# A change to a kernel

A Trainium2 kernel in raw Bass. Each change is traced through the code before it is run; then its result is given, and at the end why.

## The inputs

From the reference program:

~~~python
D_MODEL = 1024
BATCH = 1
SEQ = 2048
DEPTH = 1
DEC_BATCH = 1
DEC_SEQ = 32
PAST_LEN = 1024
CHUNK = 64
PLE_DIM = 256
EPS = 1e-6
N_BRANCH = 3
A_HEAD_DIM = 64
A_HEADS = D_MODEL // 128
A_KV_HEADS = 2
A_WIDTH = A_HEADS * A_HEAD_DIM
A_KV_WIDTH = A_KV_HEADS * A_HEAD_DIM
IDX_HEADS = 4
IDX_DIM = 64
IDX_W_SCALE = (IDX_HEADS * IDX_DIM) ** -0.5
TOPK_MAX = 256
Q_BLOCK = 128
B_WIDTH = D_MODEL // 2
B_GROUPS = 4
B_CHUNK = 128
C_WIDTH = D_MODEL // 2
C_CONV = 31
SPLIT_WIDTHS = (A_WIDTH, A_KV_WIDTH, A_KV_WIDTH, IDX_HEADS * IDX_DIM, IDX_DIM, IDX_HEADS, A_WIDTH,
                2 * B_WIDTH, B_WIDTH, 2 * C_WIDTH, C_WIDTH, N_BRANCH * D_MODEL)
IN_COLS = sum(SPLIT_WIDTHS)
kernel_name = "hybrid_dsa_gmlp_conformer_stream_step"
_drawn_inputs = setup_inputs
def setup_inputs(seed: int = 0) -> dict:
    key = jax.random.key(seed)
    ks = jax.random.split(key, 32)
    f32 = jnp.float32
    def nrm(k, shape, scale):
        return jax.random.normal(k, shape, f32) * scale
    return {
        'x_prompt': nrm(ks[0], (BATCH, SEQ, D_MODEL), 1.0),
        'x_sample': nrm(ks[1], (DEC_BATCH, DEC_SEQ, D_MODEL), 1.0),
        'cache_k': nrm(ks[2], (DEPTH, DEC_BATCH, PAST_LEN, A_KV_HEADS, A_HEAD_DIM), 1.0),
        'cache_v': nrm(ks[3], (DEPTH, DEC_BATCH, PAST_LEN, A_KV_HEADS, A_HEAD_DIM), 1.0),
        'cache_idx_k': nrm(ks[4], (DEPTH, DEC_BATCH, PAST_LEN, IDX_DIM), 1.0),
        'state_conv': nrm(ks[5], (DEPTH, DEC_BATCH, C_CONV - 1, C_WIDTH), 0.5),
        'p_prompt': nrm(ks[6], (DEPTH, BATCH, SEQ, PLE_DIM), 1.0),
        'p_sample': nrm(ks[7], (DEPTH, DEC_BATCH, DEC_SEQ, PLE_DIM), 1.0),
        'norm_g': 1.0 + nrm(ks[8], (DEPTH, D_MODEL), 0.05),
        'w_in': nrm(ks[9], (DEPTH, D_MODEL, IN_COLS), D_MODEL ** -0.5),
        'gmlp_ln_g': 1.0 + nrm(ks[10], (DEPTH, B_WIDTH), 0.05),
        'gmlp_ln_b': nrm(ks[11], (DEPTH, B_WIDTH), 0.02),
        'gmlp_ws': nrm(ks[12], (DEPTH, B_GROUPS, B_CHUNK, B_CHUNK), B_CHUNK ** -0.5),
        'gmlp_bs': 1.0 + nrm(ks[13], (DEPTH, B_GROUPS, B_CHUNK), 0.05),
        'conv_w': nrm(ks[14], (DEPTH, C_CONV, C_WIDTH), C_CONV ** -0.5),
        'conv_b': nrm(ks[15], (DEPTH, C_WIDTH), 0.02),
        'conv_ln_g': 1.0 + nrm(ks[16], (DEPTH, C_WIDTH), 0.05),
        'conv_ln_b': nrm(ks[17], (DEPTH, C_WIDTH), 0.02),
        'w_branch_a': nrm(ks[18], (DEPTH, A_WIDTH, D_MODEL), A_WIDTH ** -0.5),
        'w_branch_b': nrm(ks[19], (DEPTH, B_WIDTH, D_MODEL), B_WIDTH ** -0.5),
        'w_branch_c': nrm(ks[20], (DEPTH, C_WIDTH, D_MODEL), C_WIDTH ** -0.5),
        'w_out': nrm(ks[21], (DEPTH, D_MODEL, D_MODEL), D_MODEL ** -0.5),
        'ple_norm_g': 1.0 + nrm(ks[22], (DEPTH, D_MODEL), 0.05),
        'w_ple_gate': nrm(ks[23], (DEPTH, D_MODEL, D_MODEL), D_MODEL ** -0.5),
        'w_ple': nrm(ks[24], (DEPTH, PLE_DIM, D_MODEL), PLE_DIM ** -0.5),
        'final_norm_g': 1.0 + nrm(ks[25], (D_MODEL,), 0.05),
    }
def setup_inputs(seed=0):
    import zlib
    import numpy as np
    out = dict(_drawn_inputs(seed))
    spreads = {}
    factors = {'gmlp_ln_b': 2.758,
     'gmlp_bs': 6.35,
     'conv_b': 8.0,
     'conv_ln_g': 5.398,
     'conv_ln_b': 26.67,
     'ple_norm_g': 23.915,
     'cache_k': 3.47}
    for name, (base, spread) in spreads.items():
        noise = np.random.default_rng([zlib.crc32(name.encode()), seed]).standard_normal(out[name].shape)
        drawn = base * np.exp(spread * noise) if base else spread * noise
        out[name] = __import__('jax').numpy.asarray(drawn.astype(out[name].dtype))
    for name, factor in factors.items():
        out[name] = (out[name] * factor).astype(out[name].dtype)
    return out
~~~

## The kernel

This version passes the check below. Parts that the changes do not touch are left out, as marked.

~~~python
from contextlib import ExitStack
import numpy as np
import concourse.bass as bass
import concourse.mybir as mybir
from concourse.alu_op_type import AluOpType as ALU
F32 = mybir.dt.float32
F32R = mybir.dt.float32r
BF16 = mybir.dt.bfloat16
I32 = mybir.dt.int32
I16 = mybir.dt.int16
U16 = mybir.dt.uint16
U8 = mybir.dt.uint8
ACT = mybir.ActivationFunctionType
AX = mybir.AxisListType
P = 128
D = 1024
KD = D // P
SEQ, DEC, PAST = 2048, 32, 1024
TILES = SEQ // P + 1
DT = TILES - 1
TOK = SEQ + DEC
SPAN = 416
EPS = 1e-6
# ... lines 24 to 42 left out
class Steps:
    def __init__(self, eng, sem):
        self.eng, self.sem, self.base, self.n = eng, sem, 0, 0
    def did(self, ins):
        ins.then_inc(self.sem, 1)
        self.n += 1
    def wait(self):
        self.eng.wait_ge(self.sem, self.base + self.n)
# ... lines 51 to 54 left out
    vec = steps.eng
# ... lines 56 to 58 left out
    for _ in range(3):
# ... lines 60 to 68 left out
class Sbuf:
    def __init__(self, nc, at):
        self.nc, self.at = nc, at
    def __call__(self, name, shape, dt=F32):
        size = {F32: 4, F32R: 4, I32: 4, BF16: 2, I16: 2, U16: 2, U8: 1}[dt]
        n = int(np.prod(shape[1:])) * size
        n = (n + 31) // 32 * 32
        t = self.nc.alloc_sbuf_tensor_at(name, shape, dt, offset=self.at)
        self.at += n
        assert self.at <= self.nc.sbuf_usable_end, (name, self.at)
        return t
def f32(ap):
    return ap.bitcast(F32)
def at(t, n=P):
# ... lines 83 to 87 left out
def doubled(eng, dst, src, sem):
    eng.dma_start(dst[0:HD], src).then_inc(sem, 16)
    eng.dma_start(dst[HD:P], src).then_inc(sem, 16)
def stage_constants(c):
    pos, chunk = c.pos, c.chunk
    made, step, scale_made = c.sem("c_made"), c.sem("c_step"), c.sem("c_scale_made")
# ... lines 94 to 99 left out
    def vector(vec):
# ... lines 101 to 104 left out
        steps.did_wait(vec.tensor_scalar(c.lim[:], chunk[:], 1.0, float(CHUNK), ALU.add, ALU.mult))
    c.wait_for_scale = lambda eng: eng.wait_ge(scale_made, HEADS)
    return Programs(gpsimd=gpsimd, vector=vector)
LEFT = CONV - 1
EXT = LEFT + SEQ + LEFT + DEC
CONVS = EXT - LEFT
DEC_AT = SEQ + LEFT
CW_SPAN = CONVS // 5
CONV_SPANS = [(a, CW_SPAN) for a in range(0, CONVS, CW_SPAN)]
# ... lines 114 to 124 left out
HELD = [(0, 2), (2, 5)]
# ... lines 126 to 155 left out
    before = sum(len(scores_in(i, x)) for i in range(FIRST_SCORE[0], j + 1) for x in range(len(SPANS)) if (i, x) < (j, b))
# ... lines 157 to 169 left out
    at = (j - CONV_FROM) * len(SPANS) + b
# ... lines 171 to 173 left out
    at = int(u * UNIT_SPANS)
# ... lines 175 to 180 left out
LOADED = [(9, 0), (4, 1), (12, 2), (5, 1), (13, 0), (6, 1), (14, 2), (7, 1), (15, 0), (DT, 1), (11, 2), (2, 1), (10, 0), (3, 1), (8, 2)]
# ... lines 182 to 190 left out
        self.fills, self.make, self.add = fills, make, add
def stage_select(c):
    nc, sb = c.nc, Sbuf(c.nc, c.after_convolve)
# ... lines 194 to 206 left out
    S = c.sem
# ... lines 208 to 214 left out
    turn = {t: [x for x, k in LOADED if k == slot[t]].index(t) for t, _ in LOADED}
    early = high[0][:].bitcast(F32)
    def edge(t):
        return t if t == DT else min(t, 3)
    def sync(sp, load_v):
        def load(t):
            n, k = keys_of(t), slot[t]
            if turn[t]:
                sp.wait_ge(stored[k], turn[t] * 16)
            sp.dma_start(key[k][:, 0:n], c.SC_dram[t, :, 0:n].bitcast(I32)).then_inc(full[k], 16)
        def store(t):
            n, k = keys_of(t), slot[t]
            sp.wait_ge(done[k], turn[t] + 1)
# ... lines 228 to 236 left out
        for t, _ in LOADED[:KEYS]:
            load(t)
        for t in range(2):
            sp.wait_ge(early_done, t + 1)
            sp.dma_start(c.ND_dram[t, :, 0:PIECE], early[:, t * PIECE:(t + 1) * PIECE]).then_inc(early_stored, 16)
# ... lines 242 to 257 left out
    def constants(pool):
        pool.iota(iota[:], pattern=[[1, PIECE]], base=0, channel_multiplier=0).then_inc(iota_made, 1)
        pool.memset(a_start[:], 0.5 - 2 ** 15).then_inc(a_set, 1)
        for n in a_sizes:
            pool.memset(a_full[n][:], float(n - 2 * TOPK + 1)).then_inc(a_set, 1)
    class Search:
# ... lines 264 to 271 left out
        def step(self):
            act, do, t, b = self.act, self.steps.did_wait, ACT_TILES[self.turn], self.bit
            n = keys_of(t)
            bias = a_bias[:] if b < 15 else a_start[:]
            if b == 15:
                act.wait_ge(a_set, 1 + len(a_sizes))
                act.wait_ge(ready, self.turn + 1)
# ... lines 279 to 283 left out
            else:
                act.activation(a_found[self.turn % 2][:], a_sign[:], ACT.Identity, scale=-0.5, bias=bias).then_inc(found, 1)
                self.turn, self.bit = self.turn + 1, 15
    def vector(vec):
        steps = Steps(vec, own_steps)
        do = steps.did_wait
        def search(src, junk, first):
            do(vec.tensor_scalar(cand[:], c.zero[:], float(first + 2 ** 15), None, ALU.add))
            for b in reversed(range(16)):
                do(vec.tensor_scalar(junk, src, cand[:], 0.0, ALU.is_ge, ALU.add, accum_out=cnt[:]))
                do(vec.tensor_scalar(g[:], cnt[:], float(TOPK), float(2 ** b), ALU.is_ge, ALU.mult))
                do(vec.tensor_scalar(cand[:], g[:], cand[:], -(2.0 ** (b - 1)) if b else -1.0, ALU.add, ALU.add))
        def prepare(t):
# ... lines 297 to 301 left out
            vec.wait_ge(full[slot[t]], turn[t] * 16 + 16)
# ... lines 303 to 311 left out
        def finish(t, threshold, off):
# ... lines 313 to 321 left out
            do(vec.tensor_scalar(need[:], cnt[:], -1.0, float(TOPK), ALU.mult, ALU.add))
# ... lines 323 to 326 left out
            for x, (a, w) in enumerate(pieces(n)):
# ... lines 328 to 336 left out
        def offer(x):
            prepare(ACT_TILES[x])
            vec.sem_inc(ready, 1)
# ... lines 340 to 342 left out
        def without_search(t):
            nd, far = early[:, t * PIECE:(t + 1) * PIECE], high[1][:].bitcast(F32)[:, 0:PIECE]
# ... lines 345 to 349 left out
        for x in range(SEQ // PIECE):
            do(vec.tensor_scalar(q_from[:, x, :], c.qpos[:], -float(x * PIECE), None, ALU.add))
        for tiles, n in ((slice(0, 4), PIECE), (slice(DT, TILES), keys_of(DT))):
            do(vec.tensor_scalar(lim_from[:, tiles], c.lim[:, tiles], -float(n - PIECE), None, ALU.add))
            do(vec.tensor_scalar(q_tail[:, tiles], c.qpos[:, tiles], -float(n - PIECE), None, ALU.add))
# ... lines 355 to 376 left out
def stage_gmlp(c):
    nc, sb = c.nc, Sbuf(c.nc, c.after_convolve)
    PAIRS = [range(t, min(t + 2, TILES)) for t in range(0, TILES, 2)]
    NORMED = [range(0, 4), range(4, 8), range(8, 12), range(12, TILES)]
    RING, LAG = 7, 3
# ... lines 382 to 384 left out
    w_raw = Sbuf(nc, sb.at)("g_wraw", [P, 4, P])
    ob = [sb(f"g_ob{p}", [P, 4, 2 * P]) for p in range(2)]
    offset = sb("g_offset", [P, 4, P])
    gain = sb("g_gain", [P, 4])
    ln_g = sb("g_lng", [P, BW])
    ln_b = sb("g_lnb", [P, BW])
    stats = sb("g_stats", [P, TILES, 6])
    mean, var, rstd, tmp = (sb(f"g_{n}", [P, TILES]) for n in ("mean", "var", "rstd", "tmp"))
    late = Sbuf(nc, c.after_project)
# ... lines 394 to 401 stand in the diff
        S("g_" + n) for n in ("const_full", "bias_full", "w_turned", "w_ready", "offset_product", "offset_read", "gain_turned", "gain_read"))
    v_full, uz_full, stored = ([S(f"g_{n}{p}") for p in range(2)] for n in ("v_full", "uz_full", "stored"))
    turned, copied, measured, normed, mixed, mix_read, multiplied, gated = (
        S("g_" + n) for n in ("turned", "copied", "measured", "normed", "mixed", "mix_read", "multiplied", "gated"))
    v_stored = c.normed_v_stored
    cols = lambda i: slice(PAIRS[i][0] * P, min((PAIRS[i][-1] + 1) * P, TOK))
# ... lines 408 to 410 left out
    MIX = 7
    TURN_AT, MIX_AT = (0, 4), (2, 6)
    first_span = c.gmlp_span = GMLP_FROM[0] * len(SPANS) + GMLP_FROM[1]
    c.gmlp_spans = LAG + len(PAIRS)
    def load_v(sp, i):
        if i == 0:
            c.wait_for_stored(sp, GATED_UNIT_STORED - 1)
        if i >= 2:
            sp.wait_ge(turned, PAIRS[i - 2].stop)
        sp.dma_start(vT[i % 2][:, :, 0:wide(i)], rows_of(S_GV, i)).then_inc(v_full[i % 2], 16)
    def sync(sp, rest_of_units, load_y):
# ... lines 422 to 436 left out
        rest_of_units(float("inf"))
# ... lines 438 to 441 left out
        for i in range(4, len(PAIRS) + 6):
            if i < len(PAIRS):
                load_v(sp, i)
            if i == len(PAIRS) + 1:
                sp.wait_ge(turned, TILES)
                load_y(sp, 0)
            if i == len(PAIRS) + 5:
# ... lines 449 to 452 left out
            if i >= 6:
                store(i - 6)
                if i - 4 < len(PAIRS):
                    load_uz(i - 4)
        for p in range(2):
            sp.wait_ge(stored[p], 16 * len(range(p, len(PAIRS), 2)))
    def turn(pe, t):
# ... lines 460 to 463 left out
        for s in range(4):
            last = pe.transpose(c.psum[:, bank, s * P:(s + 1) * P], vT[i % 2][:, s, (t % 2) * P:(t % 2 + 1) * P], c.ident[:])
        last.then_inc(turned, 1)
    def mix(pe, t):
        rows = real(t)
        pe.wait_ge(normed, t + 1)
# ... lines 470 to 473 left out
        for g in range(4):
            last = pe.matmul(c.psum[:, MIX, g * P:(g + 1) * P], vn[t % RING][0:rows, g, :], wT[0:rows, g, :], start=True, stop=True)
        last.then_inc(mixed, 1)
    def events(d):
        work = [(k, "turn", 2 * d + x) for x, k in enumerate(TURN_AT)] + [(k, "mix", 2 * (d - LAG) + x) for x, k in enumerate(MIX_AT)]
        return sorted((k, what, t) for k, what, t in work if 0 <= t < TILES) if d >= 0 else []
    def tensor_in(pe, j, b, k):
# ... lines 481 to 483 left out
        for at_k, what, t in events(d):
            if at_k == k:
                (turn if what == "turn" else mix)(pe, t)
        if (d, k) == (2, 1):
            pe.wait_ge(const_full, 64)
            for g in range(4):
                last = pe.transpose(c.psum[:, MIX, g * P:(g + 1) * P], w_raw[:, g, :], c.ident[:])
            last.then_inc(w_turned, 1)
        if (d, k) == (2, 5):
            pe.wait_ge(w_ready, 2)
            for g in range(4):
                last = pe.matmul(c.psum[:, MIX, g * P:(g + 1) * P], ln_b[:, g * P:(g + 1) * P], wT[:, g, :], start=True, stop=True)
            last.then_inc(offset_product, 1)
        if (d, k) == (3, 0):
            pe.wait_ge(offset_read, 1)
            for g in range(4):
                last = pe.transpose(c.psum[:, MIX, g * P:(g + 1) * P], ln_g[:, g * P:(g + 1) * P], c.ident[:])
            last.then_inc(gain_turned, 1)
    def scalar_in(act, j, b):
        for _, what, t in events(j * len(SPANS) + b - first_span):
            if what == "turn":
# ... lines 505 to 508 left out
    def vector(vec):
# ... lines 510 to 529 left out
        def root(tiles):
            cut = slice(tiles.start, tiles.stop)
            s = lambda n: stats[:, cut, n]
            vec.wait_ge(measured, tiles.stop)
            do(vec.tensor_tensor(mean[:, cut], s(1), s(4), ALU.add))
            do(vec.tensor_tensor(var[:, cut], s(2), s(5), ALU.add))
            do(vec.tensor_tensor(tmp[:, cut], s(1), s(4), ALU.subtract))
            do(vec.tensor_scalar(mean[:, cut], mean[:, cut], 0.5, None, ALU.mult))
            do(vec.scalar_tensor_tensor(out=tmp[:, cut], in0=tmp[:, cut], scalar=0.25, in1=tmp[:, cut], op0=ALU.mult, op1=ALU.mult))
            do(vec.scalar_tensor_tensor(out=var[:, cut], in0=var[:, cut], scalar=1.0 / BW, in1=tmp[:, cut], op0=ALU.mult, op1=ALU.add))
            do(vec.tensor_scalar(var[:, cut], var[:, cut], EPS, None, ALU.add))
            rsqrt(steps, rstd[:, cut], var[:, cut], tmp[:, cut])
        def norm(t):
            ins = vec.tensor_scalar(flat(t), flat(t), mean[:, t:t + 1], rstd[:, t:t + 1], ALU.subtract, ALU.mult)
            if t == DT:
                do(ins)
                do(vec.tensor_tensor(flat(t), flat(t), ln_g[:], ALU.mult))
                ins = vec.tensor_tensor(flat(t), flat(t), ln_b[:], ALU.add)
            ins.then_inc(normed, 1)
        def shift(t):
# ... lines 550 to 553 left out
                vec.wait_ge(stored[i % 2], 16 * (i // 2))
            if t == DT:
                vec.wait_ge(bias_full, 16)
                vec.tensor_tensor(dst, mixture, bias[:], ALU.add).then_inc(mix_read, 1)
                return
            for g in range(4):
                vec.scalar_tensor_tensor(out=dst[:, g, :], in0=mixture[:, g, :], scalar=gain[:, g:g + 1], in1=offset[:, g, :],
# ... lines 561 to 582 stand in the diff
                continue
            p, w = i % 2, wide(i)
            pool.wait_ge(uz_full[p], 32 * (i // 2 + 1))
            pool.tensor_tensor(uT[p][:, :, 0:w], uT[p][:, :, 0:w], zT[p][:, :, 0:w], ALU.mult).then_inc(multiplied, 1)
            pool.wait_ge(multiplied, i + 1)
            pool.wait_ge(mix_read, tiles.stop)
            pool.tensor_tensor(ob[p][:, :, 0:w], ob[p][:, :, 0:w], uT[p][:, :, 0:w], ALU.mult).then_inc(gated, 1)
    def wait_for_gated(eng):
        eng.wait_ge(gated, len(PAIRS))
        for p in range(2):
            eng.wait_ge(stored[p], 16 * len(range(p, len(PAIRS), 2)))
# ... lines 594 to 597 left out
class Swish:
    def __init__(self, load, sync, stores, tensor_in, vector, scalar_in, sums_in):
        self.load, self.sync, self.stores, self.tensor_in = load, sync, stores, tensor_in
        self.vector, self.scalar_in, self.sums_in = vector, scalar_in, sums_in
def stage_swish(c):
    nc, X = c.nc, len(CONV_SPANS)
    early, sb = Sbuf(nc, c.after_convolve), Sbuf(nc, c.after_project)
# ... lines 605 to 637 stand in the diff
        sp.dma_start(y[x % YS][:], c.Y_dram[:, :, span(x)].rearrange("s q t -> q s t")).then_inc(y_full[x % YS], 16)
    def load_gate(sp, x):
        if x:
            sp.wait_ge(gated, x)
        gates = c.T_dram[S_ZC:S_ZC + 4].rearrange("s q t -> q s t")
        if x < X - 1:
            sp.dma_start(z[:], gates[:, :, span(x)]).then_inc(z_full, 16)
        else:
            sp.dma_start(z[:, :, 0:PROMPT_LAST], gates[:, :, LAST:SEQ]).then_inc(z_full, 16)
            sp.dma_start(z[:, :, DEC_LAST:], gates[:, :, SEQ:TOK]).then_inc(z_full, 16)
    def store(sp, x):
        sp.wait_ge(gated, x + 1)
        dst, src = c.B_dram[2].rearrange("s q t -> q s t"), y[x % YS]
        if x < X - 1:
# ... lines 652 to 655 left out
    def sync(sp):
        c.wait_for_gated(sp)
        load(sp, 2)
        c.wait_for_stored(sp, SWISH_GATE_STORED - 1)
        load_gate(sp, 0)
        load(sp, 3)
    def stores(sp, first_queries):
# ... lines 663 to 673 stand in the diff
    def store_tails(act):
        act.wait_ge(tail_copied, 2)
        act.dma_start(c.O["conv_prompt"], tails[:, 0, :]).then_inc(tails_stored, 16)
        act.dma_start(c.O["conv_sample"], tails[:, 1, :]).then_inc(tails_stored, 16)
    def wait_for_span_stored(eng, x):
        eng.wait_ge(y_stored[x % YS], 16 * (len(range(x % YS, X, YS)) + (x == X - 1)))
    c.store_tails, c.wait_for_span_stored = store_tails, wait_for_span_stored
    def total(pe, bank, values, sem):
# ... lines 682 to 689 stand in the diff
        if at_slice == 0:
            pe.wait_ge(added, x + 1)
            if x == 0:
                c.wait_for_mixed(pe)
                pe.wait_ge(ones_made, 1)
            else:
                pe.wait_ge(centred, x)
# ... lines 697 to 708 stand in the diff
                                   c.ident[:])
            if s % 2:
                ins.then_inc(tail_turned, 1)
# ... lines 712 to 732 stand in the diff
        for n, bank in enumerate((5, 7)):
            vec.wait_ge(tail_turned, n + 1)
            vec.tensor_copy(tails[:, :, 2 * n * P:2 * (n + 1) * P].rearrange("q u (s n) -> q s u n", s=2),
                            c.psum[0:LEFT, bank, :].rearrange("q (s u n) -> q s u n", s=2, u=2)).then_inc(tail_copied, 1)
# ... lines 737 to 750 stand in the diff
            act.activation(y[x % YS][:, s, :], y[x % YS][:, s, :], ACT.Silu, scale=c.parT[:, s, CONV + 1:CONV + 2],
                           bias=c.parT[:, s, CONV + 2:CONV + 3]).then_inc(acted, 1)
    def add(pool, x):
        pool.wait_ge(y_full[x % YS], 16 * (x // YS + 1))
        if x == 0:
            c.wait_for_mixed(pool)
        else:
# ... lines 758 to 762 left out
    def add_squares(pool, x):
        pool.wait_ge(squared, x + 1)
        pool.tensor_tensor(squares[:, 0:2, :], squares[:, 0:2, :], squares[:, 2:4, :], ALU.add).then_inc(squares_halved, 1)
        pool.wait_ge(squares_halved, x + 1)
        pool.tensor_tensor(squares[:, 0, :], squares[:, 0, :], squares[:, 1, :], ALU.add).then_inc(squares_added, 1)
    def gate(pool, x):
        pool.wait_ge(acted, 4 * x + 4)
        pool.wait_ge(z_full, 16 * x + (16 if x < X - 1 else 32))
        dst = y[x % YS]
        if x < X - 1:
# ... lines 773 to 778 left out
    def sums_in(pool, j):
        for n, what, x in SUMS:
            if min((first_slice + n) // (KD * len(SPANS)), SLOTS - 1) == j:
                (add if what == "add" else add_squares if what == "add_squares" else gate)(pool, x)
# ... lines 783 to 786 left out
def attend_loads(c):
    NV, HALF = PAST // P + 1, DT // 2
    row = lambda h, col: Sbuf(c.nc, c.scores_at + (h * SEQ + col) * 4)
    c.vraw = [row(1, 512)("a_vraw0", [P, HALF, P]), row(0, SEQ - HALF * P)("a_vraw1", [P, HALF, P])]
    c.vsraw = row(4, SEQ - NV * P)("a_vsraw", [P, NV, P])
    sb = row(6, 512)
    c.kraw = kraw = [sb(f"a_kraw{g}", [P, FIRST_KEYS]) for g in range(KVH)]
    c.kraw_rest = [row(2 + g, 512)(f"a_krest{g}", [P, SEQ - FIRST_KEYS]) for g in range(KVH)]
    sb = row(7, 1024)
    c.new_k = [sb(f"a_newk{g}", [P, DEC]) for g in range(KVH)]
    sb = Sbuf(c.nc, c.j_w_at)
    q_first = sb("a_qfirst", [P, HEADS, P])
    sb = Sbuf(c.nc, c.j_whi1_at + 2048)
    k_first = c.k_first = [[sb(f"a_kfirst{x}{g}", [P, P], F32R) for x in range(2)] for g in range(KVH)]
    c.nd_first = nd_first = Sbuf(c.nc, c.j_whi1_at)("a_ndfirst", [P, P])
    qs = c.qs_first = Sbuf(c.nc, c.j_wlo1_at)("a_qsfirst", [P, HEADS, P], F32R)
    q_full, steps = c.sem("a_qfirst_full"), c.sem("a_first_steps")
# ... lines 804 to 811 left out
    def split_first(pool):
        c.wait_for_job(pool, SLOTS - 2)
        pool.wait_ge(c.k_full, 64)
        for g in range(KVH):
            hi, lo = k_first[g]
            pool.tensor_tensor(hi[:], kraw[g][:, 0:P], c.zero[:].to_broadcast([P, P]), ALU.add).then_inc(steps, 1)
# ... lines 818 to 821 left out
        pool.tensor_tensor(qs[:], q_first[:], c.zero[:].unsqueeze(1).to_broadcast([P, HEADS, P]), ALU.add).then_inc(steps, 1)
# ... lines 823 to 831 left out
def stage_convolve(c):
    nc, sb = c.nc, Sbuf(c.nc, c.after_project)
    W = CW_SPAN + LEFT
    parT = c.parT
    stateT = sb("v_stateT", [P, 4, LEFT])
    zeros, ones = sb("v_zeros", [P, LEFT]), sb("v_ones", [P, LEFT])
    start = sb.at
    a, g, y0, y1, y_out, next_taps, taps = (sb(f"v_{n}", [P, w]) for n, w in (
        ("a", W), ("g", W), ("y0", CW_SPAN), ("y1", CW_SPAN), ("yout", CW_SPAN), ("next_taps", CONV + 1), ("taps", CONV + 1)))
    x_in = [sb(f"v_x{p}", [P, W]) for p in range(2)]
    y = (y0, y1)
    RING = 5
    product = [sb(f"v_product{r}", [P, CW_SPAN]) for r in range(RING)]
    c.after_convolve = sb.at
    under = Sbuf(nc, start)
    par = under("v_par", [P, CW])
    state = under("v_state", [LEFT, CW])
    assert under.at <= sb.at
    S = c.sem
# ... lines 851 to 858 left out
    def load(sp, u):
# ... lines 860 to 871 left out
        if u and x == 0:
            last = x_in[(u - 1) % 2]
# ... lines 874 to 886 left out
        sp.sem_inc(unit_full, 1)
    def move(sp, u):
        s, x = u // 5, u % 5
        pieces = [(c.Y_dram[s, :, x * CW_SPAN:(x + 1) * CW_SPAN], y_out[:])]
        if u == UNITS - 1:
            last = x_in[u % 2]
# ... lines 893 to 898 left out
        sp.sem_inc(unit_moved, 1)
# ... lines 900 to 944 left out
    def turn_parameters(pe):
        c.wait_for_scores(pe)
        pe.wait_ge(par_full, 80)
        for s in range(4):
            pe.transpose(c.psum[:, 5, s * 64:s * 64 + CONV + 3], par[0:CONV + 3, s * P:(s + 1) * P], c.ident[0:CONV + 3, 0:CONV + 3])
            last = pe.transpose(c.psum[:, 6, s * 64:s * 64 + LEFT], state[:, s * P:(s + 1) * P], c.ident[0:LEFT, 0:LEFT])
        last.then_inc(par_turned, 1)
# ... lines 952 to 955 left out
    def fills(pool):
        c.wait_for_early(pool)
        pool.memset(zeros[:], 0.0).then_inc(fills_made, 1)
        pool.memset(ones[:], 1.0).then_inc(fills_made, 1)
# ... lines 960 to 962 left out
def stage_trunk(c):
    nc = c.nc
    sb = Sbuf(nc, c.after_hT)
# ... lines 966 to 972 left out
    XS, XNS = 8, 4
# ... lines 974 to 977 left out
    ssq, var, rstd, tmp = (nb(f"n_{n}", [P, TILES]) for n in ("ssq", "var", "rstd", "tmp"))
    NS, NAT = PAST + DEC, HD + IH
# ... lines 980 to 984 left out
    S = c.sem
# ... lines 986 to 989 left out
    swish = stage_swish(c)
# ... lines 991 to 1005 left out
    g_full, squared, normed, turned, hi_done, lo_done = (S("n_" + n) for n in ("g_full", "squared", "normed", "turned", "hi", "lo"))
# ... lines 1007 to 1046 left out
    def sync(sp):
        for t in range(TILES):
            if t >= XS:
                sp.wait_ge(normed, t - XS + 1)
# ... lines 1051 to 1118 left out
    def scalar(act):
# ... lines 1120 to 1131 left out
        def evacuate(j, b):
# ... lines 1133 to 1151 left out
            elif b in (1, 4):
                first, end = HELD[0 if b == 1 else 1]
# ... lines 1154 to 1235 left out
    def tensor(pe):
        def turn(t):
            pe.wait_ge(normed, t + 1)
# ... lines 1239 to 1241 left out
            for k in range(KD):
                last = pe.transpose(pT[t % 2][:, k, :], xn[t % XNS][:, k * P:(k + 1) * P], c.ident[:])
            last.then_inc(turned, 1)
# ... lines 1245 to 1256 left out
        def span(j, b):
# ... lines 1258 to 1272 left out
            for k in range(KD):
                for q, (w, h) in enumerate(((w_hi, c.hT_hi), (w_hi, c.hT_lo), (w_lo, c.hT_hi))):
                    last = pe.matmul(bank, w[p][:, k, :], h[:, k, t0:t0 + SPAN], start=(k == 0 and q == 0), stop=(k == KD - 1 and q == 2))
# ... lines 1276 to 1281 left out
            last.then_inc(bank_full, 1)
        def turn_cache():
            pe.wait_ge(cache_full, 32)
            pe.wait_ge(bank_read, finished(1))
            for t in range(PAST // P):
                last = pe.transpose(cacheT[:, t * P:(t + 1) * P], cache[:, t].rearrange("q u d -> q (u d)"), c.ident[:])
            last.then_inc(cache_turned, 1)
        def turn_index_keys(group):
# ... lines 1290 to 1294 left out
            for n, t in enumerate(tiles):
                last = pe.transpose(c.psum[0:real(t), bank, n * NAT:(n + 1) * NAT], ikw[0:NAT, at(t)], c.ident[0:NAT, 0:NAT])
            last.then_inc(iw_turned, 1)
        def turn_keys_and_values(i):
# ... lines 1299 to 1301 left out
            for s in range(2):
                last = pe.transpose(c.psum[:, 5, s * P:(s + 1) * P], kvT[:, s, :], c.ident[:])
            last.then_inc(kv_turned, 1)
# ... lines 1305 to 1324 left out
    def vector(vec):
        steps = Steps(vec, norm_steps)
        def root(tiles):
            cols = slice(tiles.start, tiles.stop)
            vec.wait_ge(squared, tiles.stop)
            steps.did_wait(vec.tensor_scalar(var[:, cols], ssq[:, cols], 1.0 / D, EPS, ALU.mult, ALU.add))
            rsqrt(steps, rstd[:, cols], var[:, cols], tmp[:, cols])
        def norm(t):
            if t >= XNS:
                vec.wait_ge(turned, t - XNS + 1)
            vec.scalar_tensor_tensor(out=xn[t % XNS][:], in0=x_in[t % XS][:], scalar=rstd[:, t:t + 1], in1=g_rows[:],
                                     op0=ALU.mult, op1=ALU.mult).then_inc(normed, 1)
# ... lines 1337 to 1344 left out
        for b, tiles in enumerate(GROUPS):
# ... lines 1346 to 1360 left out
        vec.sem_inc(cache_read, 1)
        vec.sem_inc(ik_ready, 1)
# ... lines 1363 to 1365 left out
        for g, (tiles, bank) in enumerate(IW_GROUPS):
# ... lines 1367 to 1411 left out
        self.weigh, self.finish, self.end = weigh or nothing, finish or nothing, end or nothing
ORDER = [0, 3, 4, 1, 5, 2] + list(range(6, TILES))
def stage_attend(c):
    nc, sb = c.nc, Sbuf(c.nc, c.first)
    NS, NV, HALF = PAST + DEC, PAST // P + 1, DT // 2
    merge_buffers(c)
    QK, PT, PO = 2, (2, 3, 4, 7), (5, 6)
    RING = len(PT)
# ... lines 1420 to 1427 left out
    L = [scores(f"a_l{h}", [P, SEQ]) for h in range(HEADS)]
# ... lines 1429 to 1441 left out
    second.at = c.j_wlo1_at - 4096
# ... lines 1443 to 1449 left out
    S = c.sem
# ... lines 1451 to 1484 left out
        group.tiles = []
# ... lines 1486 to 1495 left out
    FREE, AHEAD = 3, 4
    for group in groups:
        group.due, group.exponentials = [[] for _ in group.tiles], [[] for _ in group.tiles]
    for group in groups[KVH:]:
        previous, older = groups[group.n - 1], groups[group.n - 2]
        kept = lambda group: len(group.tiles) - min(4, len(group.tiles) // 2)
        tiles = len(previous.tiles)
        window = [(older, x) for x in range(max(0, len(older.tiles) - FREE, kept(older) - 1), len(older.tiles))]
        window += [(previous, x) for x in range(kept(previous))]
        for n, unit in enumerate(group.units):
            beside, x = window[n * len(window) // len(group.units)]
            beside.due[x].append((group, unit))
            if unit[1] == len(parts(group.keys)) - 1:
                late = x + AHEAD if beside is previous else max(0, x + AHEAD - len(beside.tiles))
# ... lines 1510 to 1532 left out
    def sync(sp):
# ... lines 1534 to 1571 left out
        for i in range(TILES):
# ... lines 1573 to 1576 left out
            if i == DT:
                _, _, u, _, nk, _, _ = last_prompt.tiles[-1]
# ... lines 1579 to 1609 left out
    def gpsimd(pool):
# ... lines 1611 to 1622 left out
        def gate(group):
# ... lines 1624 to 1627 left out
        def end(group):
# ... lines 1629 to 1632 left out
        def late_split(n):
# ... lines 1634 to 1639 left out
            pool.tensor_tensor(hi, src, zero.to_broadcast(list(src.shape)), ALU.add).then_inc(late_steps, 1)
# ... lines 1641 to 1684 left out
        for rows, tiles in ((P, slice(0, NV - 1)), (DEC, slice(NV - 1, NV))):
# ... lines 1686 to 1694 left out
    def tensor(pe):
        def turn(group, x):
            kt, w, u, nu, nk, n, _ = group.tiles[x]
# ... lines 1698 to 1701 left out
            for r, h in enumerate(group.heads):
                last = pe.transpose(c.psum[0:w, PT[u], r * P:(r + 1) * P], L[h][:, kt * P:kt * P + w], c.ident[:])
            last.then_inc(pt_full, 1)
        def turn_cache(group):
            x, u, nu, n = group.cached
            g, tiles, _, _ = cached_keys(x)
            pe.wait_ge(cache_full, 64)
            pe.wait_ge(pt_free[u], nu)
            for r, t in enumerate(tiles):
                last = pe.transpose(c.psum[:, PT[u], r * P:(r + 1) * P], cache[g][:, t].rearrange("q u d -> q (u d)"), c.ident[:])
            last.then_inc(pt_full, 1)
# ... lines 1713 to 1735 left out
        def weigh(group, x, following):
            kt, w, u, nu, nk, n, _ = group.tiles[x]
# ... lines 1738 to 1757 left out
    def scalar(act):
        def high(n):
            hi, _, src, (sem, count) = splits[n]
            act.wait_ge(sem, count)
# ... lines 1762 to 1774 left out
        def turned(group, x):
            kt, w, u, nu, nk, n, _ = group.tiles[x]
# ... lines 1777 to 1780 left out
        def end(group):
# ... lines 1782 to 1785 left out
        def finish(group):
            kt, w, u, nu, nk, n, _ = group.tiles[-1]
# ... lines 1788 to 1792 left out
    def vector(vec):
        def split(n):
            hi, lo, src, _ = splits[n]
            vec.wait_ge(hi_made, n + 1)
            vec.tensor_tensor(lo, src, f32(hi), ALU.subtract).then_inc(operands, 1)
        vec.sem_inc(mark, 1)
        split(0)
        split(1)
        def unit(group, unit):
# ... lines 1802 to 1810 left out
            if s:
                _, _, _, _, previous, uses_of_bank, _ = group.units[(h - 4 * group.g) * len(parts(group.keys)) + s - 1]
                vec.wait_ge(qk_read[previous], uses_of_bank + 1)
            vec.wait_ge(qk_full, n + 1)
            vec.sem_inc(mark, 1)
# ... lines 1816 to 1841 left out
        def end(group):
            if group.cached:
                x, u, nu, n = group.cached
                vec.wait_ge(cache_hi, x + 1)
                _, _, hi, lo = cached_keys(x)
                vec.tensor_tensor(lo, c.psum[:, PT[u], :], f32(hi), ALU.subtract).then_inc(pt_free[u], 1)
                vec.wait_ge(pt_free[u], nu + 1)
                vec.sem_inc(cache_ready, 1)
                vec.sem_inc(cache_turned, 1)
# ... lines 1851 to 1857 left out
    def wait_for_bank(eng, n):
        if n < QK:
            eng.wait_ge(qk_read[n], len(range(n, units, QK)))
        elif n in PT:
            eng.wait_ge(pt_free[PT.index(n)], in_slot[PT.index(n)])
        else:
            eng.wait_ge(po_read[PO.index(n)], TILES)
# ... lines 1865 to 1868 left out
def merge_buffers(c):
    nc, sb = c.nc, Sbuf(c.nc, c.first)
# ... lines 1871 to 1880 left out
    c.m_first_full = [c.sem(f"m_first_full{x}") for x in range(2)]
    c.m_row_full = [None] + [c.sem(f"m_row_full{x}") for x in (1, 2)]
    c.m_first_hi, c.m_first_lo = c.sem("m_first_hi"), c.sem("m_first_lo")
    c.m_o_full = [c.sem(f"m_o_full{u}") for u in range(2)]
    c.m_o_hi_done, c.m_o_lo_done = c.sem("m_o_hi_done"), c.sem("m_o_lo_done")
# ... lines 1886 to 1893 left out
def stage_merge(c):
    nc = c.nc
    sb = Sbuf(nc, c.m_after_weights)
# ... lines 1897 to 1902 left out
    tmp = [sb(f"m_tmp{x}", [P, SPAN]) for x in range(2)]
    c.m_after_tmp = sb.at
    assert sb.at <= c.m_o0_at
    sb = Sbuf(nc, c.m_after_rows)
    c.m_gates_at = sb.at
    gate = [sb(f"m_gate{x}", [P, 2, SPAN]) for x in range(4)]
    c.m_after_gates = sb.at
    weights, rows, o_hi, o_lo = c.m_weights, c.m_rows, c.m_o_hi, c.m_o_lo
    S = c.sem
# ... lines 1912 to 1920 left out
    def sync(sp):
        attended(sp)
        for s, (span, b) in enumerate(MERGED):
# ... lines 1924 to 1927 left out
            for n in range(4):
# ... lines 1929 to 1931 left out
                sp.dma_start(gate[n][:], c.T_dram[slot:slot + 2, :, cols(s)].rearrange("s q t -> q s t")).then_inc(g_full[n], 16)
# ... lines 1933 to 1938 left out
    def tensor(pe):
        for s in range(STEPS):
# ... lines 1941 to 1947 left out
            for n in range(8):
# ... lines 1949 to 1952 left out
                for k in range(4):
                    for q, (wt, o) in enumerate(((w_hi, o_hi), (w_hi, o_lo), (w_lo, o_hi))):
                        last = pe.matmul(c.psum[:, n, 0:SPAN], wt[:, k, n * P:(n + 1) * P], o[u][:, k, :],
                                         start=(k == 0 and q == 0), stop=(k == 3 and q == 2))
                last.then_inc(product, 1)
# ... lines 1958 to 1972 left out
    def vector(vec):
# ... lines 1974 to 1978 left out
        for s, (span, b) in enumerate(MERGED):
            x = s % 3
            for n in range(8):
# ... lines 1982 to 1991 left out
                vec.tensor_tensor(dst, c.psum[:, n, 0:SPAN], gate[n // 2][:, n % 2, :], ALU.mult).then_inc(gated, 1)
# ... lines 1993 to 1999 left out
def stage_finish(c):
# ... lines 2001 to 2005 left out
    sb = Sbuf(nc, c.m_o1_at)
# ... lines 2007 to 2010 left out
    sb = Sbuf(nc, c.m_merged_at)
# ... lines 2012 to 2015 left out
    sb = Sbuf(nc, c.m_o0_at)
    wg_lo += [sb(f"f_wglo{k}", [P, D], F32R) for k in range(4, KD)]
    assert sb.at <= c.scores_at
    sb = Sbuf(nc, c.m_gates_at)
# ... lines 2020 to 2024 left out
    sb = Sbuf(nc, c.m_after_gates)
# ... lines 2026 to 2031 left out
    var, rstd, tmp = sb("f_var", [P, 1]), sb("f_rstd", [P, 1]), sb("f_tmp", [P, 1])
    RAWS = 6
    sb = Sbuf(nc, c.scores_at + 3 * D * 4)
# ... lines 2035 to 2039 left out
    S = c.sem
# ... lines 2041 to 2046 left out
    out_product, added, squared, normed, x_turned, h_hi_done, h_lo_done, p_turned = (
# ... lines 2048 to 2079 left out
    def early(sp):
        sp.dma_start(ple_g[:], c.I["ple_norm_g"].partition_broadcast(P)).then_inc(pleg_full, 16)
        c.merged_stored(sp, 0)
        load(sp, 0)
# ... lines 2084 to 2103 left out
    def tensor(pe):
        def three(bank, lhs_hi, lhs_lo, w_hi, w_lo, ks, row_ready=None):
            for half in range(2):
                cols = slice(half * 512, half * 512 + 512)
                for k in range(ks):
                    if row_ready and half == 0:
                        pe.wait_ge(row_ready, k + 1)
                    for q, (a, w) in enumerate(((lhs_hi, w_hi), (lhs_lo, w_hi), (lhs_hi, w_lo))):
                        rhs = w[k][:, cols] if isinstance(w, list) else w[:, k, cols]
                        last = pe.matmul(pair(bank)[:, cols], a[:, k, :], rhs,
# ... lines 2114 to 2125 left out
        for t in range(TILES):
            p, m = t % 2, t // 2
            pe.wait_ge(normed, t + 1)
# ... lines 2129 to 2216 left out
    def vector(vec):
        steps = Steps(vec, own_steps)
        do = steps.did_wait
        def root(col):
            do(vec.tensor_scalar(var[:], ssq[:, col:col + 1], 1.0 / D, EPS, ALU.mult, ALU.add))
            rsqrt(steps, rstd[:], var[:], tmp[:])
# ... lines 2223 to 2227 left out
        def norm(t):
            vec.wait_ge(squared, t + 1)
            root(0)
            vec.wait_ge(x_turned, t)
            vec.scalar_tensor_tensor(out=xn[:], in0=x[t % 2][:], scalar=rstd[:], in1=ple_g[:], op0=ALU.mult,
                                     op1=ALU.mult).then_inc(normed, 1)
            vec.wait_ge(normed, t + 1)
        def end(t):
# ... lines 2236 to 2286 left out
def build(nc, I, O, stages=None):
    with ExitStack() as ctx:
        c = Shared()
        c.nc, c.I, c.O = nc, I, O
        c.lasting_sem = lambda name: ctx.enter_context(nc.semaphore(name))
        passing, held = ExitStack(), []
        def sem(name):
            held.append(passing.enter_context(nc.semaphore(name)))
            return held[-1]
# ... lines 2296 to 2301 left out
        c.sem, c.release_semaphores = sem, release_semaphores
        c.psum = ctx.enter_context(nc.psum_tensor("psum", [P, 8, 512], F32))
        sb = Sbuf(nc, (nc.sbuf_base + 31) // 32 * 32)
        c.ident = sb("ident", [P, P])
        c.zero = sb("zero", [P, 1])
        c.k_full, c.v_full, c.nd_first_full = (c.lasting_sem("a_" + n) for n in ("k_full", "v_full", "nd_first_full"))
        c.kv_stored, c.tails_stored, c.nat_stored, c.normed_v_stored = (
            c.lasting_sem(n) for n in ("t_kv_stored", "w_tails_stored", "t_nat_stored", "g_v_stored"))
# ... lines 2310 to 2334 left out
        def _(sp):
# ... lines 2336 to 2339 left out
        def _(pool):
            pool.memset(c.zero[:], 0.0).then_inc(identity_step, 1)
            pool.memset(c.ident[:], 0.0).then_inc(identity_step, 1)
# ... lines 2343 to 2349 left out
        def _(act):
# ... lines 2351 to 2354 left out
        def _(vec):
# ... lines 2356 to 2359 left out
        def _(pe):
# ... lines 2361 to 2369 left out
    arrays, I, O = {}, {}, {}
# ... lines 2371 to 2373 left out
        I[name] = nc.dram_tensor(f"in_{name}", a.shape, F32, kind="ExternalInput").ap()
# ... lines 2375 to 2380 left out
~~~

## The check

Each version is built for the chip and then run in the instruction-level simulator with its race detector on. The run must end, and the outputs must be finite and agree with the reference within bounds. A version can fail by a data race, a semaphore race, a deadlock, NaN or inf, wrong values, a read of memory that it has not written, or a refusal by the build. The simulator fills memory that was never written with NaN and refuses most reads of bytes that still belong to an earlier tile. The race detector takes semaphore waits and drains, with what follows from them, as order. Queue order serves between TensorE's matmuls and transposes, except in the row-tile case below; on another engine it does not order a compute instruction's write after an earlier compute instruction's read, whatever the distance. It also counts as data races, when nothing orders them, two engines on one PSUM bank and 32-partition quadrant, reads included; two matmuls from different row tiles of one tiling mode into one bank and quadrant; and two Pool instructions in which different Q7 cores both read or both write the same 16 partitions, the cores being counted from each operand's start partition. A wait on an engine's compute instruction covers its earlier compute instructions. Most reads of SBUF or PSUM bytes last written under another tensor's name are refused, padding included.

## Change 1, to the kernel above

~~~diff
--- before.py
+++ after.py
@@ -394,8 +394,10 @@
     uT, zT = ([late(f"g_{n}{p}", [P, 4, 2 * P]) for p in range(2)] for n in ("uT", "zT"))
     bias = late("g_bias", [P, 4, P])
     late.at += 2048
-    c.ones_at = late.at
+    c.swish_at = late.at
     assert late.at + P * 4 <= c.after_convolve
+    c.swish_ones = late("w_ones", [P, P])
+    c.swish_ones_made = c.sem("w_ones")
     S = c.sem
     own_steps, parts = S("g_steps"), S("g_parts")
     const_full, bias_full, w_turned, w_ready, offset_product, offset_read, gain_turned, gain_read = (
@@ -561,22 +563,32 @@
                                          op0=ALU.mult, op1=ALU.add).then_inc(parts, 1)
             vec.wait_ge(parts, 4 * t + 4)
             vec.sem_inc(mix_read, 1)
+        order = [(d, k, what) for d in range(LAG + len(PAIRS)) for k, what, _ in events(d)]
+        def first_behind(tiles, n):
+            last = order.index((tiles[-1] // 2, TURN_AT[tiles[-1] % 2], "turn"))
+            mixes = [x for x in range(last, len(order)) if order[x][2] == "mix"]
+            at = last if tiles.start == 0 else mixes[n]
+            return order[at][0:2]
         for d in range(LAG + len(PAIRS)):
             if d == 2:
                 weights()
-            for _, what, t in events(d):
+            for k, what, t in events(d):
                 if what == "turn":
                     measure(t)
-                    for tiles in NORMED:
-                        if t == tiles[-1]:
-                            root(tiles)
-                            for x in tiles:
-                                norm(x)
                 else:
                     shift(t)
+                for tiles in NORMED:
+                    if first_behind(tiles, 0) == (d, k):
+                        root(tiles)
+                    if first_behind(tiles, 1) == (d, k):
+                        for x in tiles:
+                            norm(x)
             if d == 2:
                 offsets()
                 gains()
+            if d == 8:
+                c.wait_for_moved(vec)
+                vec.memset(c.swish_ones[:], 1.0 / CW).then_inc(c.swish_ones_made, 1)
     def gates_in(pool, j):
         for i, tiles in enumerate(PAIRS):
             if (first_span + LAG + i) // len(SPANS) != j:
@@ -605,33 +617,37 @@
     wide = [P, 4, CW_SPAN]
     y0, y1, squares = early("w_y0", wide), early("w_y1", wide), early("w_squares", wide)
     halves = early("w_halves", [P, 2, CW_SPAN])
-    var = early("w_var", [P, CW_SPAN])
+    diagonal = early("w_diagonal", [P, CW_SPAN])
     keys = c.scores_at + (6 * SEQ + 512) * 4
     assert early.at <= keys
     early.at = keys + KVH * FIRST_KEYS * 4
-    rstd, tmp = (early(f"w_{n}", [P, CW_SPAN]) for n in ("rstd", "tmp"))
+    var, rstd, tmp = (early(f"w_{n}", [P, 4]) for n in ("var", "rstd", "tmp"))
     tails = early("w_tails", [LEFT, 2, CW])
     z, y2, y3 = (sb("w_" + n, wide) for n in ("z", "y2", "y3"))
-    assert sb.at <= c.ones_at
-    ones = Sbuf(nc, c.ones_at)("w_ones", [P, P])
+    assert sb.at <= c.swish_at
+    ones = c.swish_ones
     y = [y0, y1, y2, y3]
     YS = len(y)
     S = c.sem
     own_steps = S("w_steps")
     y_full, y_stored = ([S(f"w_{n}{p}") for p in range(YS)] for n in ("y_full", "y_stored"))
-    z_full, ones_made, tail_turned, tail_copied = (S("w_" + n) for n in ("z_full", "ones", "tail_turned", "tail_copied"))
+    z_full, tail_turned, tail_copied = (S("w_" + n) for n in ("z_full", "tail_turned", "tail_copied"))
+    ones_made = c.swish_ones_made
     tails_stored = c.tails_stored
     halved, added, summed, centred, squared, squares_halved, squares_added, var_summed, var_read, normed, acted, gated = (
         S("w_" + n) for n in ("halved", "added", "summed", "centred", "squared", "squares_halved", "squares_added", "var_summed",
                               "var_read", "normed", "acted", "gated"))
+    spread, diagonal_made, diagonal_full = (S("w_" + n) for n in ("spread", "diagonal_made", "diagonal_full"))
     span = lambda x: slice(x * CW_SPAN, (x + 1) * CW_SPAN)
-    SUM = 5
+    SUM, VARS, ROOTS = 5, 6, 7
+    BLOCKS = [0, P, 2 * P, CW_SPAN - P]
+    KEPT = CW_SPAN - 3 * P
     LAST = (X - 1) * CW_SPAN
     PROMPT_LAST, DEC_LAST = SEQ - LAST, DEC_AT - LAST
-    STEP, SQUARES = 20, 15
+    STEP, SQUARES, SPREAD = 20, 15, 21
     first_slice = (c.gmlp_span + c.gmlp_spans) * KD
     SUMS = sorted([(STEP * x - 10, "add", x) for x in range(X)] + [(STEP * x + 6, "add_squares", x) for x in range(X)]
-                  + [(STEP * x + 44, "gate", x) for x in range(X)])
+                  + [(STEP * x + 31, "gate", x) for x in range(X)])
     def load(sp, x):
         if x >= YS:
             sp.wait_ge(y_stored[x % YS], 16)
@@ -663,11 +679,11 @@
         for x in range(X):
             if x == X - 1:
                 first_queries(sp)
+            if x + 1 < X:
+                load_gate(sp, x + 1)
             store(sp, x)
             if x + YS < X:
                 load(sp, x + YS)
-            if x + 1 < X:
-                load_gate(sp, x + 1)
         sp.wait_ge(tails_stored, 32)
         for p in range(YS):
             sp.wait_ge(y_stored[p], 16 * (len(range(p, X, YS)) + (p == (X - 1) % YS)))
@@ -682,8 +698,14 @@
         pe.matmul(c.psum[:, bank, 0:CW_SPAN], ones[:], values, start=True, stop=True).then_inc(sem, 1)
     def tensor_in(pe, j, b, k):
         n = (j * len(SPANS) + b) * KD + k - first_slice
-        if n == STEP * X:
+        if n == STEP * X + 8:
             turn_tails(pe)
+        if n >= SPREAD and (n - SPREAD) % STEP == 0 and (n - SPREAD) // STEP < X:
+            x = (n - SPREAD) // STEP
+            pe.wait_ge(diagonal_full, x + 1)
+            if x:
+                pe.wait_ge(normed, x)
+            total(pe, ROOTS, diagonal[:], spread)
         x, at_slice = divmod(n, STEP)
         if not 0 <= x < X:
             return
@@ -697,12 +719,14 @@
             total(pe, SUM, halves[:, 0, :], summed)
         if at_slice == SQUARES:
             pe.wait_ge(squares_added, x + 1)
-            if x >= 2:
-                pe.wait_ge(var_read, x - 1)
-            total(pe, 6 + x % 2, squares[:, 0, :], var_summed)
+            if x:
+                pe.wait_ge(var_read, x)
+            for i, at in enumerate(BLOCKS):
+                last = pe.matmul(c.psum[:, VARS, i:i + 1], squares[:, 0, at:at + P], ones[:, 0:1], start=True, stop=True)
+            last.then_inc(var_summed, 1)
     def turn_tails(pe):
         pe.wait_ge(centred, X)
-        pe.wait_ge(var_read, X - 1)
+        pe.wait_ge(normed, X)
         for s in range(4):
             for u in range(2):
                 ins = pe.transpose(c.psum[0:LEFT, (5, 7)[s // 2], (2 * (s % 2) + u) * P:(2 * (s % 2) + u + 1) * P], c.tailsT[:, s, u, :],
@@ -712,21 +736,32 @@
     def vector(vec):
         steps = Steps(vec, own_steps)
         do = steps.did_wait
-        c.wait_for_gated(vec)
-        vec.memset(ones[:], 1.0 / CW).then_inc(ones_made, 1)
         def centre(x):
             vec.wait_ge(summed, x + 1)
             mean = c.psum[:, SUM, 0:CW_SPAN].unsqueeze(1).to_broadcast([P, 4, CW_SPAN])
             vec.tensor_tensor(y[x % YS][:], y[x % YS][:], mean, ALU.subtract).then_inc(centred, 1)
-        def norm(x):
+        def root(x):
             vec.wait_ge(var_summed, x + 1)
-            vec.tensor_scalar(var[:], c.psum[:, 6 + x % 2, 0:CW_SPAN], EPS, None, ALU.add).then_inc(var_read, 1)
+            vec.tensor_scalar(var[:], c.psum[:, VARS, 0:4], EPS, None, ALU.add).then_inc(var_read, 1)
             vec.wait_ge(var_read, x + 1)
             rsqrt(steps, rstd[:], var[:], tmp[:])
-            every = rstd[:].unsqueeze(1).to_broadcast([P, 4, CW_SPAN])
+            if x:
+                vec.wait_ge(spread, x)
+            else:
+                c.wait_for_gated(vec)
+            for i in range(3):
+                vec.tensor_scalar(diagonal[:, i * P:(i + 1) * P], c.ident[:], rstd[:, i:i + 1], float(CW), ALU.mult,
+                                  ALU.mult).then_inc(diagonal_made, 1)
+            vec.tensor_scalar(diagonal[:, 3 * P:], c.ident[:, P - KEPT:P], rstd[:, 3:4], float(CW), ALU.mult, ALU.mult).then_inc(diagonal_made, 1)
+            vec.wait_ge(diagonal_made, 4 * x + 4)
+            vec.sem_inc(diagonal_full, 1)
+        def norm(x):
+            vec.wait_ge(spread, x + 1)
+            every = c.psum[:, ROOTS, 0:CW_SPAN].unsqueeze(1).to_broadcast([P, 4, CW_SPAN])
             vec.tensor_tensor(y[x % YS][:], y[x % YS][:], every, ALU.mult).then_inc(normed, 1)
         centre(0)
         for x in range(X):
+            root(x)
             if x + 1 < X:
                 centre(x + 1)
             norm(x)
@@ -737,14 +772,16 @@
     def scalar_in(act, j, b):
         end = (j * len(SPANS) + b + 1) * KD - first_slice
         for x in range(X):
-            if end == (STEP * x + 44) // KD * KD:
-                swish(act, x)
-        for x in range(X):
             if end == (STEP * x + 4) // KD * KD:
                 act.wait_ge(centred, x + 1)
                 if x:
                     act.wait_ge(var_summed, x)
+                else:
+                    act.wait_ge(c.normed_v_stored, 16)
                 act.activation(squares[:], y[x % YS][:], ACT.Square).then_inc(squared, 1)
+        for x in range(X):
+            if end == (STEP * x + 30) // KD * KD:
+                swish(act, x)
     def swish(act, x):
         act.wait_ge(normed, x + 1)
         for s in range(4):
~~~

### Trace

**1. The hunks.**
- gmlp allocation: `c.ones_at` becomes `c.swish_at`. `w_ones` and its semaphore are now made in `stage_gmlp`.
- gmlp vector: root and norm of each `NORMED` group move behind events chosen by `first_behind`. The ones memset moves to d == 8.
- swish buffers: `diagonal` takes the old `var` place. `var, rstd, tmp` become [P, 4]. `tails` moves down.
- Semaphores `spread`, `diagonal_made`, `diagonal_full`. Banks VARS=6, ROOTS=7. The gate slice moves from 44 to 31.
- SP: `load_gate(x+1)` before `store(x)`.
- PE: the variance becomes four one-column matmuls, a spread matmul is added, and tails move to slice 108.
- vector: `root` is split from `norm`, and `wait_for_gated` moves inside `root(0)`.
- Act: squares(0) waits for `normed_v_stored`, squares come before swish, and swish is at +30.

**2. Arithmetic of the new variance.** LEFT=30, so CONVS=2110, CW_SPAN=422, X=5, KEPT=38, BLOCKS=[0,128,256,294]. `squares[:, 0, at:at+P]` is stationary and `ones[:, 0:1]` moving, so column i of bank 6 holds, on partition p, the mean square of token at+p. Each matmul has `start=True` on its own column. Clearing bits leaves the data, as the Trainium skill's PSUM page states, and nothing accumulates. Block 3 repeats tokens 294–383, which are unused: `diagonal[:, 3 * P:]` is 38 columns (384–421) and takes `ident[:, 90:128]`, so column 384+j selects partition 90+j, which is token 384+j. The factor 512 cancels 1/512 exactly. Values close.

**3. Legality.** `norm` and `root` each read one PSUM tensor. The outputs are fp32 in one bank. A pointer scalar beside an immediate already occurs in `cand` and is legal. The loop name `at` in `tensor_in` shadows the function; no printed line there calls it.

**4. Space and the place of ones.** z, y2 and y3 take 3×6752=20256 bytes. uT/zT 16384, bias 2048 and a skip of 2048 put `w_ones` at 20480–20992, so the assert holds. Convolve's `product[4]` lies at 20160–21856 of the same base. Can the d == 8 memset hit a live product? `c.wait_for_moved(vec)` stands before it; its body is left out, but its name and `move` point to the last `y_out` being moved, which follows the products. Could it deadlock? `rest_of_units(float("inf"))` precedes SP's loads for i ≥ 4, and vector has already passed `measure` for later pairs, so the moves were issued. Closed. PE waits `ones_made` before its first use.

**5. gmlp reorder.** Turns sit at k=0,4 and mixes at k=2,6.
- Group 0–3: root and norm at (1,4), as before.
- 4–7: the last turn is (3,4). Root goes at (3,6), norm at (4,2) after `shift(2)`. Mix 4 is at (5,2).
- 8–11: root (5,6), norm (6,2) after `shift(6)`. Mix 8 is at (7,2).
- 12–16: the last turn is (8,0). Root (8,2), norm (8,6) after `shift(11)`. Mix 12 is at (9,2).

Does a shift wait for a mix whose norm stands behind it? Shift 11 needs normed 12, given at (6,2). No cycle. Ring: tile 16 uses vn[2], last used by tile 9, mixed at (7,6). `normed` still rises in tile order.

**6. Removing the gated wait ahead of centre(0).** Which writes lost their cover? gmlp's two vT, seven vn and wT are 8192+14336+2048=24576 bytes if lines 382–384 hold just these in that order (left out), so ob starts there. Swish has squares at 13504–20256, halves to 23648 and diagonal to 25344. vn[2], which holds tile DT, is at 12288–14336 and overlaps squares; its store is a DMA. Act's `act.wait_ge(c.normed_v_stored, 16)` covers that. The mixes that read vn are covered because `summed` follows `c.wait_for_mixed(pe)`, and vector's norms precede `centred`. diagonal reaches into ob[0]; `root(0)` calls `c.wait_for_gated(vec)` before its first write, which covers pool and the stores. halves is written by an unchanged `add`.

**7. The small buffers.** `var, rstd, tmp` are written in `root(0)` before or during the rsqrt, ahead of the gated wait. They lie behind `keys + KVH * FIRST_KEYS * 4`. Could that meet ob? The base values are left out. ob ends 32768 bytes past `after_convolve`; vector's own stats and gains behind it are complete by the `var_summed` chain. The printed lines show no overlap with ob, and this remains a residual risk. `tails` stays inside the bytes the old rstd, tmp and tails occupied.

**8. First and middle trips.**
- PE: n=0 SUM, n=15 VARS, n=20 SUM(1), n=21 spread(0), n=35 VARS(1), n=41 spread(1).
- Vector: centre(0), root(0), centre(1), norm(0), root(1).

root(0) needs var_summed 1 (n=15). centre(1) needs summed 2 (n=20). norm(0) needs spread 1 (n=21), whose PE wait is `diagonal_full` 1 from root(0). All run forward. root(1) waits spread 1 before rewriting diagonal, and rstd is rewritten only after `diagonal_made` 4. PE waits `normed, x` before reusing bank 7 and `var_read, x` before bank 6.

**9. First use of bank 7.** It was MIX. Its last reader is shift on vector, ahead of root(0), and `diagonal_full` 1 covers it. Bank 6 was possibly read by Act for turns; `squares_added` follows `squared`, which follows those reads. No bank conflict.

**10. Act and blocking.** Squares ends are 0, 24, 40, 64, 80; swish ends are 24, 48, 64, 88, 104. swish(0) at 24 needs n=21; (1) at 48 needs 41; (2) at 64 needs 61; (3) at 88 needs 81; (4) at 104 needs 101. Each lies inside the span that ends there, while squares at 0, 40 and 80 already reach one slice further. At 24 and 64 squares(x+1) is issued first and needs n=20 or 60 plus an earlier var_summed. The other order would delay squares, not this one. No cycle. The y overwritten by norm(x) was read by squares(x), ordered through var_summed.

**11. Pool and SP.** Pool order is add2(30), gate0(31), sq2(46), add3(50), gate1(51), sq3(66), add4(70), gate2(71), sq4(86), gate3(91), gate4(111). gate(x) needs PE slice 20x+21 and Act end ≤ 20x+30, both before its slice, hence its slot. add4 needs load(4), after store(0) and gate0, both earlier. SP's `load_gate(1)` waits gated 1, as does store(0), so the swap adds no wait. z is reused only after gate(x). Last z_full: 4·16+32=96, as waited.

**12. Tails.** n=108 follows spread(4) at 101. It waits centred 5 and normed 5, covering banks 5 and 7. Slices up to 119 exist, since the old swish(4) ran at end 120. Vector's copies stand after norm(4). Closed.

**13. Weighing.** No certain fault appears. The riskiest new access is Act's write of squares over vn[2] before gmlp is fully stored, closed by `act.wait_ge(c.normed_v_stored, 16)`. Next comes diagonal over ob[0], closed by `c.wait_for_gated(vec)` in root(0). Unprinted lines leave a small chance of a race at `w_var` or `w_ones`. A pass is expected.

Verdict before the run: it passes the check (chance of passing: 82 in 100).

### Result

The version passed the check. It also gave the right result on a Trainium2 chip.

## Why change 1 passed

A near version failed with a data race:

~~~text
RaceCondition: Single-core race (core 0)
WRITE(w_squares_169) without proper synchronization with prior op READ(g_vn2_143) that updates g_v_stored to 16, but this WRITE only waited on g_v_stored >= 0. The prior op is SDMA packets on HWDGE queue of SP (qSPDynamicHW) engines 0,1,2,3,4,5,6,7,8,9,10,11,12,13,14,15 (#290 on engine 0).
Prior Instruction I-921 :  SP DMACopy wait:S[g_mixed]>=17 out=[dt.float32@out_gmlp_sample_set:[[512, 32], [1, 512]]] in=[dt.float32@g_vn2_143_set:[[512, 32], [1, 512]]] queue=qSPDynamicHW mode=Copy oob_is_err=True cce_op=AluOpType.bypass single_packet=False ant_dge_precooked=True  update:S[g_v_stored]+=16
[cut]
~~~

From that version to this one:

~~~diff
--- before.py
+++ after.py
@@ -748,4 +748,6 @@
             if x:
                 vec.wait_ge(spread, x)
+            else:
+                c.wait_for_gated(vec)
             for i in range(3):
                 vec.tensor_scalar(diagonal[:, i * P:(i + 1) * P], c.ident[:], rstd[:, i:i + 1], float(CW), ALU.mult,
@@ -775,4 +777,6 @@
                 if x:
                     act.wait_ge(var_summed, x)
+                else:
+                    act.wait_ge(c.normed_v_stored, 16)
                 act.activation(squares[:], y[x % YS][:], ACT.Square).then_inc(squared, 1)
         for x in range(X):
~~~

The weak place is the first write of `squares`. The old vector program opened with `c.wait_for_gated(vec)`, and Act's square waits `centred`, which vector increments. So that one wait also kept the first square behind the gmlp stage. The change removes it from ahead of `centre(0)`.

The near version lacked both added waits. Its message names the pair: the write of `w_squares` against SP's DMA, instruction I-921, which reads `g_vn2` for `out_gmlp_sample` and raises `g_v_stored` by 16. That DMA waits `g_mixed` >= 17, so it starts only after all 17 mixes, but a mix being finished says nothing about a store still reading the same bytes. The write had waited on `g_v_stored` >= 0 only.

`act.wait_ge(c.normed_v_stored, 16)` gives exactly the missing order, since 16 is the full count of that one DMA. The Trainium skill's DMA page says the data has landed only at the full count.

The second added wait, `c.wait_for_gated(vec)` in `root(0)`, stands before the first `diagonal` write and waits `gated` and both `stored` semaphores. The message does not name `diagonal`; that this wait guards it from `ob` is likely, and a version lacking it alone was not run.

The trace in hindsight. The forecast was right. Step 6 decided it: it asked what the removed wait had covered and closed `squares` over vn[2] with `act.wait_ge(c.normed_v_stored, 16)`, the pair in the message. Its offsets assume the layout of left-out lines 382 to 384; the message confirms only that `g_vn2` and `w_squares` share bytes. Step 4 rested partly on the name of `c.wait_for_moved`, whose body is left out. Step 7 left the new small buffers open. The race detector's pass settles these doubts for the simulator, and the chip run gave the right result. Step 10 is right that "squares at 0, 40 and 80 already reach one slice further": the square at end 0 needs the sum at n=0, the one at 40 needs n=40 and the one at 80 needs n=80, the slice just after the span.

To carry over. When a wait is moved later or removed from one engine, list every engine that was ordered through it, and check each reused buffer against DMAs still reading the old tensor, not only against the compute that read it.
